# A change to a kernel

A Trainium2 kernel in Tile for eight cores. Each change is traced through the code before it is run; then its result is given, and at the end why.

## The inputs

From the reference program:

~~~python
D_MODEL = 1024
BATCH = 1
SEQ = 1024
DEPTH = 2
N_MIXERS = 2
PLE_DIM = 256
FFN_HIDDEN = ((8 * D_MODEL // 3 + 255) // 256) * 256
DA_HEADS = 8
DA_HEAD_DIM = D_MODEL // (2 * DA_HEADS)
Q_BLOCK = 128
NA_HEADS = 16
NA_HEAD_DIM = D_MODEL // NA_HEADS
GRID_W = 64
NA_KR = 8
NA_KC = 16
NORM_EPS = 1e-6
SUBLN_EPS = 1e-5
kernel_name = "hybrid_diffattn_natten_encoder"
_drawn_inputs = setup_float32
def setup_float32(seed: int = 0) -> dict:
    key = jax.random.key(0)
    ks = jax.random.split(key, 24)
    n_a = (DEPTH + 1) // 2
    n_b = DEPTH // 2
    D, F = D_MODEL, FFN_HIDDEN
    f32 = jnp.float32
    def nrm(k, shape, scale):
        return jax.random.normal(k, shape, f32) * scale
    return {
        "x": nrm(ks[0], (BATCH, SEQ, D), 1.0),
        "p": nrm(ks[1], (DEPTH, BATCH, SEQ, PLE_DIM), 1.0),
        "norm_mix": 1.0 + nrm(ks[2], (DEPTH, D), 0.05),
        "norm_ffn": 1.0 + nrm(ks[3], (DEPTH, D), 0.05),
        "norm_ple": 1.0 + nrm(ks[4], (DEPTH, D), 0.05),
        "norm_final": 1.0 + nrm(ks[5], (D,), 0.05),
        "da_w_qkv": nrm(ks[6], (n_a, D, 3 * D), D ** -0.5),
        "da_w_o": nrm(ks[7], (n_a, D, D), D ** -0.5),
        "da_lambda_q1": nrm(ks[8], (n_a, DA_HEAD_DIM), 0.1),
        "da_lambda_k1": nrm(ks[9], (n_a, DA_HEAD_DIM), 0.1),
        "da_lambda_q2": nrm(ks[10], (n_a, DA_HEAD_DIM), 0.1),
        "da_lambda_k2": nrm(ks[11], (n_a, DA_HEAD_DIM), 0.1),
        "da_subln": 1.0 + nrm(ks[12], (n_a, 2 * DA_HEAD_DIM), 0.05),
        "na_w_qkv": nrm(ks[13], (n_b, D, 3 * D), D ** -0.5),
        "na_b_qkv": nrm(ks[14], (n_b, 3 * D), 0.02),
        "na_rpb": nrm(ks[15], (n_b, NA_HEADS, 2 * NA_KR - 1, 2 * NA_KC - 1), 0.5),
        "na_w_o": nrm(ks[16], (n_b, D, D), D ** -0.5),
        "ffn_w_gate": nrm(ks[17], (DEPTH, D, F), D ** -0.5),
        "ffn_w_up": nrm(ks[18], (DEPTH, D, F), D ** -0.5),
        "ffn_w_down": nrm(ks[19], (DEPTH, F, D), F ** -0.5),
        "ple_w_proj": nrm(ks[20], (DEPTH, PLE_DIM, D), PLE_DIM ** -0.5),
        "ple_w_gate": nrm(ks[21], (DEPTH, D, D), D ** -0.5),
    }
def setup_float32(seed=0):
    import zlib
    import numpy as np
    out = dict(_drawn_inputs(seed))
    spreads = {}
    factors = {'norm_ple': 6.074, 'da_lambda_k1': 8.0, 'da_lambda_q2': 8.0, 'na_b_qkv': 4.336}
    for name, (base, spread) in spreads.items():
        noise = np.random.default_rng([zlib.crc32(name.encode()), seed]).standard_normal(out[name].shape)
        drawn = base * np.exp(spread * noise) if base else spread * noise
        out[name] = __import__('jax').numpy.asarray(drawn.astype(out[name].dtype))
    for name, factor in factors.items():
        out[name] = (out[name] * factor).astype(out[name].dtype)
    return out
def setup_inputs():
    return {k: jnp.asarray(v).astype(jnp.bfloat16) for k, v in setup_float32(0).items()}
~~~

## The kernel

This version passes the check below.

~~~python
import math
from contextlib import ExitStack
import numpy as np
import ml_dtypes
import concourse.bass as bass
from concourse import mybir
BF = mybir.dt.bfloat16
F32 = mybir.dt.float32
AF = mybir.ActivationFunctionType
ALU = mybir.AluOpType
AX = mybir.AxisListType
ALL8 = ("core_a", "core_b", "hbm")
GROUPS = [list(range(8))]
D = 1024
FF = 2816
def input_shard_spec():
    return {
        "x": (None, ALL8, None),
        "p": (None, None, ALL8, None),
        "na_rpb": (None, ALL8, None, None),
    }
def _consts():
    bf = ml_dtypes.bfloat16
    ident = np.eye(128, dtype=np.float32).astype(bf)
    pos = np.arange(1024)
    hi = (pos // 128 * 128).astype(np.float32)
    lo = (pos % 128).astype(np.float32)
    one = np.ones(1024, np.float32)
    qpos = np.stack([0 * one, hi, lo, one, one])
    qpos = np.stack([qpos, qpos], 1).astype(bf)
    kpos = np.zeros((8, 5, 2, 2, 1024), np.float32)
    corr = np.zeros((8, 128, 128), np.float32)
    d = np.arange(128)
    for c in range(8):
        s8 = 8.0 * 2.0 ** (-(c + 1))
        left = np.stack([-s8 * one, -s8 * one, s8 * hi, s8 * lo])
        kpos[c, 0] = 1.0
        kpos[c, 1:, 0] = left[:, None, :]
        kpos[c, 1:, 1] = -left[:, None, :]
        corr[c] = -2.0 * s8 * np.maximum(d[None, :] - d[:, None], 0)
    cols = np.arange(64)
    cs = np.clip(cols - 8, 0, 48)
    ok = (cols[None, :] >= cs[:, None]) & (cols[None, :] < cs[:, None] + 16)
    mask = np.where(ok, 0.0, -1e30).astype(np.float32)
    mask = np.concatenate([mask[::-1], mask[::-1]], 0)
    flip = np.zeros((128, 128), np.float32)
    for hh in range(2):
        for i in range(64):
            flip[hh * 64 + i, hh * 64 + 63 - i] = 1.0
    ident = np.stack([ident, flip.astype(bf)])
    return ident, qpos, kpos.astype(bf), corr.astype(bf), mask.astype(bf)
def kernel(tc, ins, outs):
    nc = tc.nc
    out = outs[0]
    ident_np, qpos_np, kpos_np, corr_np, mask_np = _consts()
    ident_d = nc.inline_tensor(ident_np, name="c_ident")
    qpos_d = nc.inline_tensor(qpos_np, name="c_qpos")
    kpos_d = nc.inline_tensor(kpos_np, name="c_kpos")
    corr_d = nc.inline_tensor(corr_np, name="c_corr")
    mask_d = nc.inline_tensor(mask_np, name="c_mask")
    rpb_pad = nc.dram_tensor("rpb_pad", [30, 128], BF)
    lam_init = 0.8 - 0.6 * math.exp(0.0)
    V, S, G, T, Y = nc.vector, nc.scalar, nc.gpsimd, nc.tensor, nc.sync
    x = ins["x"]
    PSUM = bass.MemoryType.PSUM
    es = ExitStack()
    ET = mybir.EngineType
    ORD = {ET.PE, ET.Activation, ET.DVE, ET.Pool, ET.SP}
    const = es.enter_context(tc.tile_pool(name="const", bufs=1))
    wpool = es.enter_context(tc.tile_pool(name="w", bufs=13))
    acts = es.enter_context(tc.tile_pool(name="acts", bufs=1))
    idf = const.tile([128, 2, 128], BF, name="idf")
    ident, flip = idf[:, 0, :], idf[:, 1, :]
    gnat = [const.tile([n, 128], BF, name=f"gnat{n}") for n in (16, 32)]
    gT = const.tile([128, 3, 2, 8], F32, name="gT")
    neghalf = const.tile([128, 2], F32, name="neghalf")
    G.memset(neghalf[:], -0.5)
    neglam = const.tile([128, 1], F32, name="neglam")
    subl = const.tile([128, 1], F32, name="subl")
    h = acts.tile([128, D], F32, name="h")
    hb = acts.tile([128, D], BF, name="hb")
    hT = acts.tile([128, 8, 128], BF, name="hT")
    xown = acts.tile([128, D], BF, name="xown")
    pps = acts.tile([128, 2, 256], BF, name="pps")
    pT = acts.tile([128, 2, 2, 128], BF, name="pT")
    pp = acts.tile([128, 2, D], BF, name="pp")
    recv = acts.tile([128, 8, 128], BF, name="recv")
    send = acts.tile([128, 8, 128], BF, name="send")
    recv2 = acts.tile([128, 8, 128], BF, name="recv2")
    send2 = acts.tile([128, 8, 128], BF, name="send2")
    aT = acts.tile([128, 22, 128], BF, name="aT")
    gfin = acts.tile([128, D], BF, name="gfin")
    wq1 = acts.tile([128, 8, 3, 128], BF, name="wq1")
    bias = acts.tile([128, 15, 64], BF, name="bias")
    bq = acts.tile([128, 3], F32, name="bq")
    def std(src2d):
        nk = src2d.shape[0] // 128
        def load(gate):
            t = wpool.tile([128, nk, 1024], BF, name="wt", tag="w")
            if gate is not None:
                G.tensor_copy(t[0:1, 0, 0:1], gate)
            Y.dma_start(out=t[:], in_=src2d.rearrange("(k p) c -> p k c", p=128))
            return t
        return load
    def gu_load(layer, c):
        gsrc = ins["ffn_w_gate"][layer].rearrange("(k p) f -> p k f", p=128)
        usrc = ins["ffn_w_up"][layer].rearrange("(k p) f -> p k f", p=128)
        def load(gate):
            t = wpool.tile([128, 8, 512], BF, name="gu", tag="w")
            if gate is not None:
                G.tensor_copy(t[0:1, 0, 0:1], gate)
                G.tensor_copy(t[0:1, 0, 256:257], gate)
            Y.dma_start(out=t[:, :, 0:256], in_=gsrc[:, :, c * 256:(c + 1) * 256])
            Y.dma_start(out=t[:, :, 256:512], in_=usrc[:, :, c * 256:(c + 1) * 256])
            return t
        return load
    def wp_load(gate):
        t = wpool.tile([128, 2, 2, 1024], BF, name="wpt", tag="w")
        Y.dma_start(out=t[:], in_=ins["ple_w_proj"].rearrange("l (k p) c -> p l k c", p=128))
        return t
    plan = [wp_load]
    for layer in range(2):
        w_o = ins["da_w_o"][0] if layer == 0 else ins["na_w_o"][0]
        plan += [std(w_o[i * 512:(i + 1) * 512, :]) for i in range(2)]
        plan += [gu_load(layer, c) for c in range(11)]
        plan += [std(ins["ffn_w_down"][layer, i * 512:min(i * 512 + 512, FF), :]) for i in range(6)]
        plan += [std(ins["ple_w_gate"][layer, i * 512:(i + 1) * 512, :]) for i in range(2)]
    issued = []
    def issue_to(n, gate=None):
        while len(issued) < n:
            issued.append(plan[len(issued)](gate))
            gate = None
    def weight(i):
        issue_to(i + 1)
        return issued[i]
    def rstd(pool, ss, n, eps, tag):
        r = pool.tile([128, n], F32, name=f"rs_{tag}")
        ms = pool.tile([128, n], F32, name=f"ms_{tag}")
        G.tensor_scalar(ms[:], ss, eps, None, ALU.add)
        G.tensor_tensor(r[:], ms[:], neghalf[:, 0:n], ALU.pow)
        return r
    PIECES = [(0, 1), (1, 3), (3, 5), (5, 8)]
    A2A = "R P S F -> S P R F"
    def opened(dsts, n):
        stack = ExitStack()
        cc = stack.enter_context(tc.collective(replica_groups=GROUPS, shared_outs=[d[:] for d in dsts], sems=n))
        return cc, stack
    def alltoall(cc, stack, dst, src):
        cc.remote_dma_broadcast_einops(dst[:], src[:], remote_sem=cc.sems[0], rearrange=A2A)
        cc.wait_inc(cc.sems[0], 16, acquire=[dst[:]])
        stack.close()
    def at(tiles, k, pieces=None):
        for (a, b), t in zip(pieces or PIECES, tiles):
            if k < b:
                return t[:, :, k - a, :]
    def fold(w, a0, a1, layer, eng=None):
        for k in range(8):
            w2 = w[:, k, a0:a1, :].rearrange("p a c -> p (a c)")
            (eng or V).tensor_scalar(w2, w2, gT[:, 0, layer, k:k + 1], None, ALU.mult)
    with tc.tile_pool(name="l0", bufs=1) as l0, \
         tc.tile_pool(name="ps0", bufs=2, space=PSUM) as ps0:
        Q = l0.tile([128, 2, 1024], BF, name="Q")
        K = l0.tile([128, 2, 2, 1024], BF, name="K")
        Vt = l0.tile([128, 8, 132], BF, name="Vt")
        corr = l0.tile([128, 128], BF, name="corr")
        negm = l0.tile([128, 8, 2], BF, name="negm")
        mx = l0.tile([128, 8, 2, 2], F32, name="mx")
        def unit_a(j, i):
            qt, m, hf = 2 * j + (i // 2) % 2, i % 2, i // 4
            e = (qt + 1) * 128
            lo, hi = hf * 512, (hf + 1) * 512
            if j == 0 and i % 3 == 2:
                sa = ps0.tile([128, 512], F32, name="sa", tag="tp", bufs=1)
            else:
                sa = ps0.tile([128, 512], F32, name="sa", tag="sa")
            lhs = Q[0:69, m, qt * 128:e]
            if e < hi:
                b = max(e, lo)
                T.matmul(sa[:, b - lo:512], lhs, K[0:69, 1, m, b:hi], start=True, stop=True)
            if e > lo:
                b = min(e, hi)
                diag = lo < e <= hi
                T.matmul(sa[:, 0:b - lo], lhs, K[0:69, 0, m, lo:b], start=True, stop=not diag)
                if diag:
                    T.matmul(sa[:, b - lo - 128:b - lo], ident, corr[:], start=False, stop=True)
            V.tensor_reduce(mx[:, qt, m, hf:hf + 1], sa[:], AX.X, ALU.max)
        def finish_a(j, red=True):
            if red:
                V.tensor_reduce(negm[:, 2 * j:2 * j + 2, :], mx[:, 2 * j:2 * j + 2], AX.X, ALU.max, negate=True)
            pm = ps0.tile([128, 2, 2, 128], F32, name="pm", tag="tp", bufs=1)
            for m in range(2):
                for q2 in range(2):
                    T.matmul(pm[64:65, m, q2, :], negm[:, 2 * j + q2, m:m + 1], ident, start=True, stop=True)
            S.copy(Q[64:65, :, j * 256:(j + 1) * 256], pm[64:65].rearrange("p m a b -> p m (a b)"))
        with tc.tile_pool(name="l0a", bufs=1) as l0a:
            wq = l0a.tile([128, 8, 3, 128], BF, name="wq")
            xA = [l0a.tile([128, 8, b - a, 128], BF, name=f"xA{a}") for a, b in PIECES]
            xn = l0a.tile([128, D], BF, name="xn")
            ss = l0a.tile([128, 2], F32, name="ss")
            sub_row = l0a.tile([1, 128], BF, name="sub_row")
            lam4 = l0a.tile([128, 4, 64], BF, name="lam4")
            brow = l0a.tile([3, 128], BF, name="brow")
            msk = l0.tile([128, 64], BF, name="msk")
            rp = l0.tile([30, 128], BF, name="rp")
            tab = l0.tile([128, 15, 64], BF, name="tab")
            wsrc = ins["da_w_qkv"][0].rearrange("(k p) c -> p k c", p=128)
            def ld_wq(j):
                q, me = (S, pid_s) if j < 2 else (Y, pid)
                q.dma_start(out=wq[:, :, j, :], in_=wsrc[:, :, bass.ds(me * 128 + j * 1024, 128)])
            with tc.manual_schedule(engines=ORD):
                cc, stack = opened(xA, 4)
                V.memset(ss[:], 0.0)
                S.activation(ss[:], ss[:], AF.Square)
                Y.dma_start(out=xown[:], in_=x[0, :, :])
                Y.dma_start(out=ident, in_=ident_d[0])
                Y.dma_start(out=gnat[0][:], in_=ins["norm_mix"][:, :].rearrange("l (k p) -> (l k) p", p=128))
                pid_s = nc.scalar.partition_id()
                ld_wq(0)
                ld_wq(1)
                pid = nc.sync.partition_id()
                S.activation(xn[:, 0:512], xown[:, 0:512], AF.Square, scale=1.0 / 32, accum_out=ss[:, 0:1])
                V.scalar_tensor_tensor(xn[:, 512:1024], xown[:, 512:1024], 1.0 / 1024, xown[:, 512:1024], ALU.mult, ALU.mult,
                                       accum_out=ss[:, 1:2])
                ms = l0a.tile([128, 1], F32, name="msx")
                V.tensor_scalar(ms[:], ss[:, 1:2], ss[:, 0:1], 1e-6, ALU.add, ALU.add)
                rsx = l0a.tile([128, 1], F32, name="rsx")
                G.tensor_tensor(rsx[:], ms[:], neghalf[:, 0:1], ALU.pow)
                tpg = ps0.tile([128, 16], BF, name="tpg", tag="tp", bufs=1)
                T.transpose(tpg[:], gnat[0][:], ident[0:16, 0:16])
                S.copy(gT[:, 0].rearrange("p l k -> p (l k)"), tpg[:])
                wm = ps0.tile([128, 512], F32, name="wm", tag="tp", bufs=1)
                def warm_x(n):
                    for i in range(n):
                        T.matmul(wm[:, 0:256], ident, xown[:, 0:256], start=True, stop=True)
                warm_x(4)
                for i, (a, b) in enumerate(PIECES):
                    cs = slice(a * 128, b * 128)
                    V.tensor_scalar(xn[:, cs], xown[:, cs], rsx[:], None, ALU.mult)
                    tpx = ps0.tile([128, b - a, 128], BF, name=f"tpx{i}", tag=("po", "po", "sa", "sa")[i])
                    for k in range(a, b):
                        T.transpose(tpx[:, k - a, :], xn[:, k * 128:(k + 1) * 128], ident)
                    if i == 1:
                        S.copy(hT[:, a:b, :], tpx[:])
                    else:
                        V.tensor_copy(hT[:, a:b, :], tpx[:])
                    cc.remote_dma_broadcast_einops(xA[i][:], hT[:, a:b, :], remote_sem=cc.sems[i],
                                                   repeat="R p k t -> S p R k t")
                for i in range(4):
                    cc.wait_inc(cc.sems[i], 16, acquire=[xA[i][:]])
                stack.close()
                V.memset(wq[0:1, 0, 2, 0:1], 0.0)
                ld_wq(2)
                Y.dma_start(out=Q[64:69, :, :], in_=qpos_d[:, :, :])
                Y.dma_start(out=K[64:69, :, :, :], in_=kpos_d[bass.ds(pid, 1)].squeeze(0))
                Y.dma_start(out=corr[:], in_=corr_d[bass.ds(pid, 1)].squeeze(0))
                Y.dma_start(out=sub_row[:], in_=ins["da_subln"][:, :])
                for i, nm in enumerate(("da_lambda_q1", "da_lambda_k1", "da_lambda_q2", "da_lambda_k2")):
                    Y.dma_start(out=lam4[:, i, :], in_=ins[nm][0].partition_broadcast(128))
                Y.dma_start(out=pps[:], in_=ins["p"][:, 0, :, :].rearrange("l t c -> t l c"))
                Y.dma_start(out=msk[:], in_=mask_d[:, :])
                for j in range(3):
                    Y.dma_start(out=brow[j:j + 1, :], in_=ins["na_b_qkv"][:, bass.ds(pid * 128 + j * 1024, 128)])
                for i, nm in enumerate(("norm_ffn", "norm_ple")):
                    Y.dma_start(out=gnat[1][i * 16:(i + 1) * 16, :],
                                in_=ins[nm][:, :].rearrange("l (k p) -> (l k) p", p=128))
                Y.dma_start(out=flip, in_=ident_d[1])
                issue_to(3)
                w1src = ins["na_w_qkv"][0].rearrange("(k p) c -> p k c", p=128)
                for j in range(3):
                    Y.dma_start(out=wq1[:, :, j, :], in_=w1src[:, :, bass.ds(pid * 128 + j * 1024, 128)])
                Y.dma_start(out=gfin[:], in_=ins["norm_final"][:].partition_broadcast(128))
                issue_to(11)
                warm_x(6)
                pqs = {}
                for n in range(2):
                    pqs[0, n] = ps0.tile([128, 512], F32, name="pq", tag="sb", bufs=3)
                for n in range(2):
                    pqs[1, n] = ps0.tile([128, 512], F32, name="pk", tag="po")
                def mm_qk(j, n, i):
                    for k in range(*PIECES[i]):
                        T.matmul(pqs[j, n][:], wq[:, k, j, :], at(xA, k)[:, n * 4:(n + 1) * 4, :],
                                 start=(k == 0), stop=(k == 7))
                def ev_q(n):
                    cs = slice(n * 512, (n + 1) * 512)
                    for m in range(2):
                        S.copy(Q[0:64, m, cs], pqs[0, n][m * 64:(m + 1) * 64, :])
                def ev_k(n):
                    cs = slice(n * 512, (n + 1) * 512)
                    V.tensor_copy(K[0:64, 0, 0, cs], pqs[1, n][0:64, :])
                    S.copy(K[0:64, 0, 1, cs], pqs[1, n][64:128, :])
                def dup_k(n):
                    cs = slice(n * 512, (n + 1) * 512)
                    for m in range(2):
                        V.tensor_copy(K[0:64, 1, m, cs], K[0:64, 0, m, cs])
                pvs = {}
                def mm_v(tt):
                    n = tt // 4
                    if tt % 4 == 0:
                        pvs[n] = ps0.tile([128, 4, 128], F32, name="pv", tag="sb", bufs=3)
                    for k in range(8):
                        T.matmul(pvs[n][:, tt % 4, :], at(xA, k)[:, tt, :], wq[:, k, 2, :],
                                 start=(k == 0), stop=(k == 7))
                    if tt % 4 == 3:
                        S.copy(Vt[:, n * 4:(n + 1) * 4, 0:128], pvs[n][:])
                V.memset(Vt[:, :, 128:129], 1.0)
                fold(wq, 0, 2, 0)
                for i in range(3):
                    for j, n in ((0, 0), (1, 0), (1, 1), (0, 1)):
                        mm_qk(j, n, i)
                fold(wq, 2, 3, 0)
                mm_qk(0, 0, 3)
                ev_q(0)
                mm_qk(1, 0, 3)
                ev_k(0)
                dup_k(0)
                mm_qk(1, 1, 3)
                ev_k(1)
                mm_qk(0, 1, 3)
                unit_a(0, 0)
                unit_a(0, 1)
                dup_k(1)
                ev_q(1)
                unit_a(0, 2)
                for i in range(5):
                    mm_v(i)
                    unit_a(0, 3 + i)
                V.tensor_reduce(negm[:, 0:2, :], mx[:, 0:2], AX.X, ALU.max, negate=True)
                mm_v(5)
                mm_v(6)
                finish_a(0, False)
                unit_a(1, 0)
                mm_v(7)
                unit_a(1, 1)
                ldot = l0a.tile([128, 2, 64], F32, name="ldot")
                lsum = l0a.tile([128, 2], F32, name="lsum")
                l4 = lam4[:].rearrange("p (a b) d -> p a b d", b=2)
                V.tensor_tensor(ldot[:], l4[:, :, 0, :], l4[:, :, 1, :], ALU.mult)
                V.tensor_reduce(lsum[:], ldot[:], AX.X, ALU.add)
                lexp = l0a.tile([128, 2], F32, name="lexp")
                S.activation(lexp[:], lsum[:], AF.Exp)
                V.tensor_tensor(neglam[:], lexp[:, 1:2], lexp[:, 0:1], ALU.subtract)
                V.tensor_scalar(neglam[:], neglam[:], -lam_init, None, ALU.add)
                tpg2 = ps0.tile([128, 32], BF, name="tpg2", tag="tp", bufs=1)
                T.transpose(tpg2[:], gnat[1][:], ident[0:32, 0:32])
                S.copy(gT[:, 1:3].rearrange("p a l k -> p (a l k)"), tpg2[:])
                tpsb = ps0.tile([128, 8], BF, name="tpsb", tag="tp", bufs=1)
                T.transpose(tpsb[:, 0:1], sub_row[:], ident[0:1, 0:1])
                T.transpose(tpsb[:, 4:7], brow[:], ident[0:3, 0:3])
                S.activation(subl[:], tpsb[:, 0:1], AF.Copy, scale=1.0 - lam_init)
                V.tensor_copy(bq[:], tpsb[:, 4:7])
                V.tensor_scalar(bq[:, 0:1], bq[:, 0:1], 0.125, None, ALU.mult)
                G.memset(rp[:], 0.0)
                G.dma_start(out=rp[:, 48:79], in_=ins["na_rpb"][0].rearrange("h a b -> (h a) b"))
                G.dma_start(out=rpb_pad[:, :], in_=rp[:])
                for hh in range(2):
                    G.dma_start(out=tab[hh * 64:(hh + 1) * 64],
                                in_=bass.AP(rpb_pad, hh * 15 * 128, [[1, 64], [128, 15], [1, 64]]))
        with tc.tile_pool(name="l0p", bufs=1) as l0p, tc.tile_pool(name="l0s", bufs=3) as l0s:
            PT = [l0p.tile([128, 8, 2, 256], BF, name=f"PT{i}") for i in range(2)]
            def unit_b(j, kt):
                sb = ps0.tile([128, 2, 256], F32, name="sb", tag="sb", bufs=3)
                qa, qb = 2 * j, 2 * j + 1
                ks = slice(kt * 128, (kt + 1) * 128)
                q0 = j * 256
                for m in range(2):
                    o = sb[:, m, :]
                    KL, KR = K[0:69, 0, m, ks], K[0:69, 1, m, ks]
                    if kt > qb:
                        T.matmul(o, KR, Q[0:69, m, q0:q0 + 256], start=True, stop=True)
                    elif kt < qa:
                        T.matmul(o, KL, Q[0:69, m, q0:q0 + 256], start=True, stop=True)
                    elif kt == qa:
                        T.matmul(o, KL, Q[0:69, m, q0:q0 + 256], start=True, stop=False)
                        T.matmul(o[:, 0:128], corr[:], ident, start=False, stop=True)
                    else:
                        T.matmul(o[:, 0:128], KR, Q[0:69, m, q0:q0 + 128], start=True, stop=True)
                        T.matmul(o[:, 128:256], KL, Q[0:69, m, q0 + 128:q0 + 256], start=True, stop=False)
                        T.matmul(o[:, 128:256], corr[:], ident, start=False, stop=True)
                S.activation(PT[j % 2][:, kt], sb[:], AF.Exp, scale=0.125)
            pos = {}
            def av_start(j):
                for q2 in range(2):
                    if j < 3:
                        po = ps0.tile([128, 2, 132], F32, name="po", tag="po")
                        pos[j, q2] = [po[:, m, :] for m in range(2)]
                    else:
                        pos[j, q2] = [ps0.tile([128, 132], F32, name=f"po{m}", tag=("sa", "po")[q2])[:] for m in range(2)]
            def av_mm(j, q2, m, kt):
                T.matmul(pos[j, q2][m][:, 0:129], PT[j % 2][:, kt, m, q2 * 128:(q2 + 1) * 128], Vt[:, kt, 0:129],
                         start=(kt == 0), stop=(kt == 7))
            st = {}
            def fin(j, i, q2s=(0, 1)):
                late = j >= 2
                if i == 0 and q2s[0] == 0:
                    st["r"] = l0s.tile([128, 2, 2], F32, name="r")
                    st["o2"] = l0s.tile([128, 2, 128], F32, name="o2")
                    st["o1"] = l0s.tile([128, 2, 129], F32, name="o1")
                    V.memset(st["o1"][:, :, 128:129], (128 * 1e-5) ** 0.5)
                    st["oss"] = l0s.tile([128, 2], F32, name="oss")
                    st["rs"] = l0s.tile([128, 2], F32, name="rs")
                    st["on"] = l0s.tile([128, 2, 129], BF, name="on")
                r, o2, o1, oss, rs, on = (st[k] for k in ("r", "o2", "o1", "oss", "rs", "on"))
                if i == 4:
                    c = slice(q2s[0], q2s[-1] + 1)
                    G.tensor_tensor(rs[:, c], oss[:, c], neghalf[:, 0:len(q2s)], ALU.pow)
                for q2 in q2s:
                    if i == 0:
                        for m in range(2):
                            V.reciprocal(r[:, q2, m:m + 1], pos[j, q2][m][:, 128:129])
                    if i == 1:
                        V.tensor_scalar(o2[:, q2, :], pos[j, q2][1][:, 0:128], r[:, q2, 1:2], neglam[:], ALU.mult, ALU.mult)
                    if i == 2:
                        V.scalar_tensor_tensor(o1[:, q2, 0:128], pos[j, q2][0][:, 0:128], r[:, q2, 0:1], o2[:, q2, :], ALU.mult, ALU.add)
                    if i == 3:
                        if j == 2:
                            V.scalar_tensor_tensor(on[:, q2, :], o1[:, q2, :], 1.0 / 128, o1[:, q2, :], ALU.mult, ALU.mult,
                                                   accum_out=oss[:, q2:q2 + 1])
                        else:
                            S.activation(on[:, q2, :], o1[:, q2, :], AF.Square, scale=128 ** -0.5, accum_out=oss[:, q2:q2 + 1])
                    if i == 5:
                        V.tensor_scalar(on[:, q2, 0:128], o1[:, q2, 0:128], rs[:, q2:q2 + 1], None, ALU.mult)
                if i == 6:
                    tpo = ps0.tile([128, len(q2s), 128], BF, name="tpo", tag="tp", bufs=1)
                    for q2 in q2s:
                        T.transpose(tpo[:, q2 - q2s[0], :], on[:, q2, 0:128], ident)
                    dst = send[:, 2 * j + q2s[0]:2 * j + q2s[-1] + 1, :]
                    if late:
                        V.tensor_scalar(dst, tpo[:], subl[:], None, ALU.mult)
                    else:
                        S.activation(dst, tpo[:], AF.Copy, scale=subl[:])
            def av_tail(j, i):
                if i == 0:
                    for q2 in range(2):
                        av_mm(j, q2, 0, 7)
                for kt in range(8):
                    av_mm(j, i, 1, kt)
            FIN = {2: (0, 1), 3: (2,), 4: (3,), 5: (4,), 6: (5,), 7: (6,)}
            def periods():
                for j in range(3):
                    for i in range(8):
                        unit_b(j, i)
                        if i < 6:
                            unit_a(j + 1, i + 2)
                        elif j < 2:
                            unit_a(j + 2, i - 6)
                        if i == 5:
                            V.tensor_reduce(negm[:, 2 * j + 2:2 * j + 4, :], mx[:, 2 * j + 2:2 * j + 4], AX.X, ALU.max, negate=True)
                        if j > 0 and i < 2:
                            av_tail(j - 1, i)
                        if j > 0:
                            for f in FIN.get(i, ()):
                                fin(j - 1, f)
                        if i == 6:
                            finish_a(j + 1, False)
                        if i == 4:
                            av_start(j)
                        if i >= 4:
                            for kt in ((0, 1), (2, 3), (4, 5), (6,))[i - 4]:
                                for q2 in range(2):
                                    av_mm(j, q2, 0, kt)
            def pt_tr(l):
                tpp = ps0.tile([128, 2, 128], BF, name="tpp", tag="tp", bufs=1)
                for k in range(2):
                    T.transpose(tpp[:, k, :], pps[:, l, k * 128:(k + 1) * 128], ident)
                V.tensor_copy(pT[:, l], tpp[:])
            def pp_mm(l, n):
                ppp = ps0.tile([128, 512], F32, name="ppp", tag="sb", bufs=3)
                for k in range(2):
                    T.matmul(ppp[:], pT[:, l, k, :], wp[:, l, k, n * 512:(n + 1) * 512], start=(k == 0), stop=(k == 1))
                S.activation(pp[:, l, n * 512:(n + 1) * 512], ppp[:], AF.Copy, scale=0.5)
            def warm0(n):
                wt = ps0.tile([128, 512], F32, name="warm0", tag="sb", bufs=3)
                for i in range(n):
                    T.matmul(wt[:], ident, xown[:, 0:512], start=True, stop=True)
            wp = weight(0)
            cc, stack = opened([recv], 1)
            with tc.manual_schedule(engines=ORD):
                periods()
                for i in range(8):
                    unit_b(3, i)
                    if i < 2:
                        av_tail(2, i)
                    for f in FIN.get(i, ()):
                        fin(2, f)
                    if i in (2, 3):
                        pt_tr(i - 2)
                    if i == 2:
                        av_start(3)
                    if i >= 2:
                        for m in range(2):
                            av_mm(3, 0, m, i - 2)
                    if i >= 5:
                        for kt in (2 * i - 10, 2 * i - 9):
                            for m in range(2):
                                av_mm(3, 1, m, kt)
                for q2 in range(2):
                    for kt in (6, 7):
                        for m in range(2):
                            av_mm(3, q2, m, kt)
                for q2 in range(2):
                    for f in range(4):
                        fin(3, f, (q2,))
                    fin(3, 4, (q2,))
                for n in range(3):
                    pp_mm(n // 2, n % 2)
                warm0(3)
                for q2 in range(2):
                    for f in (5, 6):
                        fin(3, f, (q2,))
                pp_mm(1, 1)
                warm0(8)
                fold(wq1, 0, 3, 1)
                V.tensor_tensor(bias[:], tab[:], msk[:].unsqueeze(1).to_broadcast([128, 15, 64]), ALU.add)
    alltoall(cc, stack, recv, send)
    with tc.manual_schedule(engines=ORD):
        issue_to(13, gate=recv[0:1, 0, 0:1])
    ps = es.enter_context(tc.tile_pool(name="ps2", bufs=3, space=PSUM))
    wk = es.enter_context(tc.tile_pool(name="wk", bufs=2))
    def tr_half(src_bf, hf, gi, layer):
        tp = ps.tile([128, 4, 128], BF, name="tph", tag="tp")
        for k in range(4):
            kk = hf * 4 + k
            T.transpose(tp[:, k, :], src_bf[:, kk * 128:(kk + 1) * 128], ident)
        V.tensor_tensor(hT[:, hf * 4:(hf + 1) * 4, :], tp[:],
                        gT[:, gi, layer, hf * 4:(hf + 1) * 4].unsqueeze(2).to_broadcast([128, 4, 128]), ALU.mult)
    def warm(n):
        wt = ps.tile([128, 512], F32, name="warm", tag="tp")
        for i in range(n):
            T.matmul(wt[:], ident, xown[:, 0:512], start=True, stop=True)
    def half(n):
        return slice(n * 512, (n + 1) * 512)
    def sq_half(ss2, n, scale):
        junk = wk.tile([128, 512], BF, name="junk2")
        S.activation(junk[:], hb[:, half(n)], AF.Square, scale=scale, accum_out=ss2[:, n:n + 1])
    def rstd2(ss2, eps, tag):
        ms = wk.tile([128, 1], F32, name="ms")
        V.tensor_scalar(ms[:], ss2[:, 1:2], ss2[:, 0:1], eps, ALU.add, ALU.add)
        r = wk.tile([128, 1], F32, name=f"rs_{tag}")
        G.tensor_tensor(r[:], ms[:], neghalf[:, 0:1], ALU.pow)
        return ms, r
    def residual(lhs, nk, wts, resid, gi, layer):
        ss2 = wk.tile([128, 2], F32, name="ss2")
        prs = [ps.tile([128, 512], F32, name="pr", tag="acc", bufs=2) for n in range(2)]
        both = nk - 6 if nk > 8 else 0
        def mm(n, k):
            T.matmul(prs[n][:], lhs(k), wts(k, half(n)), start=(k == 0), stop=(k == nk - 1))
        for k in range(both):
            for n in range(2):
                mm(n, k)
        for n in range(2):
            cut = nk - 3 if n else nk
            for k in range(both, cut):
                mm(n, k)
            if n:
                tr_half(hb, 0, gi, layer)
                for k in range(cut, nk):
                    mm(n, k)
            V.tensor_tensor(hb[:, half(n)], prs[n][:], resid[:, half(n)], ALU.add)
            sq_half(ss2, n, 1.0 / 16)
        tr_half(hb, 1, gi, layer)
        ms, rh = rstd2(ss2, 4e-6, "b")
        return prs, ms, rh
    def update_h(prs, resid):
        for n in range(2):
            V.tensor_tensor(h[:, half(n)], prs[n][:], resid[:, half(n)], ALU.add)
    P1C = [(i * 256, (i + 1) * 256) for i in range(4)]
    def block_tail(layer, mixT, resid, pre):
        base = 1 + 21 * layer
        wo = [weight(base + i) for i in range(2)]
        with tc.manual_schedule(engines=ORD):
            if layer:
                warm(10)
            prs, ms, rh = residual(lambda k: mixT[:, k, :], 8, lambda k, cs: wo[k // 4][:, k % 4, cs], resid, 1, layer)
            r2 = wk.tile([128, 1], F32, name="r2h")
            V.reciprocal(r2[:], ms[:])
            update_h(prs, resid)
        for c0 in range(0, 11, 2):
            cc = [c for c in (c0, c0 + 1) if c < 11]
            gu = [weight(base + 2 + c) for c in cc]
            pgs = [ps.tile([128, 512], F32, name="pg", tag="mm") for c in cc]
            order = [(i, k) for kh in (0, 4) for i in range(len(cc)) for k in range(kh, kh + 4)] if c0 == 0 else \
                    [(i, k) for i in range(len(cc)) for k in range(8)]
            for i, k in order:
                T.matmul(pgs[i][:], hT[:, k, :], gu[i][:, k, :], start=(k == 0), stop=(k == 7))
            for i, c in enumerate(cc):
                pg = pgs[i]
                th = wk.tile([128, 256], F32, name="th")
                S.activation(th[:], pg[:, 0:256], AF.Tanh, scale=rh[:])
                gs = wk.tile([128, 256], F32, name="gs")
                V.scalar_tensor_tensor(gs[:], th[:], 1.0, pg[:, 0:256], ALU.add, ALU.mult)
                a = wk.tile([128, 256], BF, name="a")
                V.scalar_tensor_tensor(a[:], gs[:], r2[:], pg[:, 256:512], ALU.mult, ALU.mult)
                tpa = ps.tile([128, 2, 128], BF, name="tpa", tag="tp")
                for q in range(2):
                    T.transpose(tpa[:, q, :], a[:, q * 128:(q + 1) * 128], ident)
                S.activation(aT[:, 2 * c:2 * c + 2, :], tpa[:], AF.Copy, scale=2.0)
        wd = [weight(base + 13 + i) for i in range(6)]
        hq = wk.tile([128, D], F32, name="hq", bufs=1)
        V.tensor_tensor(hq[:], h[:], pp[:, layer, :], ALU.add)
        cc = pre()
        region = ExitStack()
        region.enter_context(tc.manual_schedule(engines=ORD))
        prs, ms, rh = residual(lambda k: aT[:, k, :], 22, lambda k, cs: wd[k // 4][:, k % 4, cs], h, 2, layer)
        for n in range(2):
            V.tensor_tensor(h[:, half(n)], prs[n][:], hq[:, half(n)], ALU.add)
        wg = [weight(base + 19 + i) for i in range(2)]
        pzs = [ps.tile([128, 512], F32, name="pz", tag="mm") for n in range(2)]
        for kh, n in ((0, 0), (0, 1), (1, 0), (1, 1)):
            for k in range(kh * 4, kh * 4 + 4):
                T.matmul(pzs[n][:], hT[:, k, :], wg[k // 4][:, k % 4, half(n)], start=(k == 0), stop=(k == 7))
        ss3 = wk.tile([128, 3], F32, name="ss3")
        tz = wk.tile([128, D], BF, name="tz", bufs=1)
        gz = wk.tile([128, D], BF, name="gz", bufs=1)
        new = hb if layer == 0 else h
        parts = ((0, 512), (512, 768), (768, 1024)) if layer else P1C
        def gate_act(i):
            a, b = parts[i]
            n = a // 512
            S.activation(tz[:, a:b], pzs[n][:, a - n * 512:b - n * 512], AF.Tanh, scale=rh[:])
            V.tensor_tensor(gz[:, a:b], tz[:, a:b], pp[:, layer, a:b], ALU.mult)
            V.tensor_tensor(new[:, a:b], gz[:, a:b], h[:, a:b], ALU.add)
        def gate_sq(i):
            a, b = parts[i]
            S.activation(tz[:, a:b], new[:, a:b], AF.Square, scale=1.0 / 32, accum_out=ss3[:, i:i + 1])
        def add_ms():
            V.tensor_scalar(ms[:], ss3[:, 1:2], ss3[:, 0:1], 1e-6, ALU.add, ALU.add)
        ms = wk.tile([128, 1], F32, name="ms")
        if layer == 0:
            for i in range(4):
                gate_act(i)
            def rest():
                for i in range(2):
                    S.activation(tz[:, half(i)], new[:, half(i)], AF.Square, scale=1.0 / 32, accum_out=ss3[:, i:i + 1])
                ms2 = wk.tile([128, 1], F32, name="ms2")
                V.tensor_scalar(ms2[:], ss3[:, 1:2], ss3[:, 0:1], 1e-6, ALU.add, ALU.add)
                rs = wk.tile([128, 1], F32, name="rs_m")
                G.tensor_tensor(rs[:], ms2[:], neghalf[:, 0:1], ALU.pow)
                return rs
            def update():
                for n in range(2):
                    V.tensor_tensor(h[:, half(n)], gz[:, half(n)], h[:, half(n)], ALU.add)
            return rest, update, region, cc
        gate_act(0)
        gate_sq(0)
        gate_act(1)
        gate_act(2)
        gate_sq(1)
        gate_sq(2)
        add_ms()
        if layer == 1:
            return ms, ss3, region, cc
    with tc.tile_pool(name="l1", bufs=1) as l1, tc.tile_pool(name="l1s", bufs=5) as l1s:
        P1 = [(0, 2), (2, 4), (4, 6), (6, 8)]
        hA = [l1.tile([128, 8, b - a, 128], BF, name=f"hA{a}") for a, b in P1]
        rsA = l1.tile([128, 8, 129], F32, name="rsA")
        rsS = l1.tile([128, 129], F32, name="rsS")
        ones = l1.tile([128, 128], BF, name="ones")
        G.memset(ones[:], 1.0)
        rest, update, region, (cc, stack) = block_tail(0, recv, xown, lambda: opened(hA + [rsA], 5))
        issue_to(25)
        bflat = bias[:].rearrange("p a b -> p (a b)")
        if True:
            for i, (a, b) in enumerate(P1):
                tpx = ps.tile([128, 2, 128], BF, name="tpx", tag="tp")
                for k in range(a, b):
                    T.transpose(tpx[:, k - a, :], hb[:, k * 128:(k + 1) * 128], ident)
                S.copy(hT[:, a:b, :], tpx[:])
                cc.remote_dma_broadcast_einops(hA[i][:], hT[:, a:b, :], remote_sem=cc.sems[i],
                                               repeat="R p k t -> S p R k t")
            warm(8)
            rs = rest()
            rhi = l1.tile([128, 2], BF, name="rhi")
            V.tensor_copy(rhi[:, 0:1], rs[:])
            V.tensor_tensor(rhi[:, 1:2], rs[:], rhi[:, 0:1], ALU.subtract)
            rhf = l1.tile([128, 2], F32, name="rhf")
            V.tensor_copy(rhf[:], rhi[:])
            dhl = l1.tile([128, 2, 128], BF, name="dhl")
            for i in range(2):
                V.tensor_scalar(dhl[:, i, :], ident, rhf[:, i:i + 1], None, ALU.mult)
            prs = ps.tile([128, 128], F32, name="prs", tag="tp")
            for i in range(2):
                T.matmul(prs[:], ones[:], dhl[:, i, :], start=(i == 0), stop=(i == 1))
            V.tensor_copy(rsS[:, 0:128], prs[:])
            V.tensor_copy(rsS[:, 128:129], rs[:])
            cc.remote_dma_broadcast_einops(rsA[:], rsS[:], remote_sem=cc.sems[4], repeat="R p f -> S p R f")
            for i in range(4):
                cc.wait_inc(cc.sems[i], 16, acquire=[hA[i][:]])
            cc.wait_inc(cc.sems[4], 16, acquire=[rsA[:]])
            stack.close()
        update()
        QB = l1.tile([128, 16, 2, 64], BF, name="QB")
        V.memset(QB[:], 0.0)
        issue_to(34, gate=hA[3][0:1, 0, 0, 0:1])
        KT = l1.tile([128, 1024], BF, name="KT")
        pqs = [ps.tile([128, 512], F32, name="pq1", tag="mm") for n in range(2)]
        pks = [ps.tile([128, 512], F32, name="pk1", tag="acc", bufs=2) for n in range(2)]
        for a, b in P1:
            for n in range(2):
                rr = slice(n * 4, (n + 1) * 4)
                for j, p in ((0, pqs[n]), (1, pks[n])):
                    for k in range(a, b):
                        T.matmul(p[:], wq1[:, k, j, :], at(hA, k, P1)[:, rr, :], start=(k == 0), stop=(k == 7))
        for n in range(2):
            rr = slice(n * 4, (n + 1) * 4)
            tqk = wk.tile([128, D], F32, name="hq", bufs=1) if n == 0 else l1.tile([128, D], F32, name="tqk")
            tq, tk = tqk[:, 0:512], tqk[:, 512:1024]
            V.tensor_tensor(tq.rearrange("p (r t) -> p r t", t=128), pqs[n][:].rearrange("p (r t) -> p r t", t=128), rsA[:, rr, 0:128], ALU.mult)
            for hh in range(2):
                hs = slice(hh * 64, (hh + 1) * 64)
                S.activation(QB[hs, n * 8:(n + 1) * 8, hh, :], tq[hs, :].rearrange("p (a b) -> p a b", b=64),
                             AF.Identity, bias=bq[hs, 0:1], scale=0.125)
            V.tensor_tensor(tk.rearrange("p (r t) -> p r t", t=128), pks[n][:].rearrange("p (r t) -> p r t", t=128), rsA[:, rr, 0:128], ALU.mult)
            V.tensor_scalar(KT[:, n * 512:(n + 1) * 512], tk, bq[:, 1:2], None, ALU.add)
        VE = l1.tile([128, 8, 128], BF, name="VE")
        VO = l1.tile([128, 8, 128], BF, name="VO")
        def make_v(t4):
            pv = ps.tile([128, 4, 128], F32, name="pv1", tag="tp")
            for t in range(4):
                tt = t4 * 4 + t
                for k in range(8):
                    T.matmul(pv[:, t, :], at(hA, k, P1)[:, tt, :], wq1[:, k, 2, :], start=(k == 0), stop=(k == 7))
            t0 = t4 * 4
            V.tensor_tensor(VE[:, t0:t0 + 4, :], pv[:], rsA[:, t0:t0 + 4, 128:129].to_broadcast([128, 4, 128]), ALU.mult)
            V.tensor_copy(VO[0:64, t0:t0 + 4, :], VE[64:128, t0:t0 + 4, :])
            if t4 == 0:
                V.tensor_copy(VO[64:128, 0:3, :], VE[0:64, 1:4, :])
            else:
                V.tensor_copy(VO[64:128, 3:7, :], VE[0:64, 4:8, :])
        cc, stack = opened([recv2], 1)
        s2 = send2[:].rearrange("p a b -> p (a b)")
        sps, Ps, sms, PTs, po = {}, {}, {}, {}, {}
        def first(r):
            return min(max(r - 4, 0), 8)
        def st_s(r):
            r0 = first(r)
            ro = (r0 - r + 7) * 64
            sp = ps.tile([128, 512], F32, name="sp", tag="mm")
            T.matmul(sp[:], QB[:, r].rearrange("p a b -> p (a b)"), KT[:, r0 * 64:r0 * 64 + 512], start=True, stop=False)
            T.matmul(sp[:], flip, bflat[:, ro:ro + 512], start=False, stop=True)
            nm = l1s.tile([128, 1], F32, name="nm")
            V.tensor_reduce(nm[:], sp[:], AX.X, ALU.max, negate=True)
            nms[r], sps[r] = nm, sp
        nms = {}
        def st_e(r):
            Ps[r] = l1s.tile([128, 512], BF, name="P")
            sms[r] = l1s.tile([128, 1], F32, name="sm")
            S.activation(Ps[r][:], sps[r][:], AF.Exp, bias=nms[r][:], accum_out=sms[r][:])
        dgs = {}
        def st_d(r):
            ri_ = l1s.tile([128, 1], F32, name="rinv")
            V.reciprocal(ri_[:], sms[r][:])
            dgs[r] = l1s.tile([128, 128], BF, name="dg")
            G.tensor_scalar(dgs[r][:], ident, ri_[:], None, ALU.mult)
        pts = {}
        def st_t(r):
            pts[r] = ps.tile([128, 4, 128], F32, name="ptp", tag="tp")
            for c in range(4):
                T.matmul(pts[r][:, c, :], Ps[r][:, c * 128:(c + 1) * 128], dgs[r][:], start=True, stop=True)
        def st_c(r):
            PTs[r] = l1s.tile([128, 4, 128], BF, name="PTs")
            if r % 5 in (1, 3):
                V.tensor_copy(PTs[r][:], pts[r][:])
            else:
                S.copy(PTs[r][:], pts[r][:])
        def st_av(r):
            r0 = first(r)
            r8, ri = r // 8, r % 8
            if ri == 0:
                po[r8] = ps.tile([128, 512], F32, name="po1", tag="acc", bufs=2)
            for hh in range(2):
                hs = slice(hh * 64, (hh + 1) * 64)
                for c in range(4):
                    vv = VE[:, r0 // 2 + c, hs] if r0 % 2 == 0 else VO[:, (r0 - 1) // 2 + c, hs]
                    T.matmul(po[r8][hs, ri * 64:(ri + 1) * 64], vv, PTs[r][:, c, hs], start=(c == 0), stop=(c == 3))
            if ri == 7:
                V.tensor_scalar(s2[:, r8 * 512:(r8 + 1) * 512], po[r8][:], bq[:, 2:3], None, ALU.add)
        for i in range(22):
            if i < 16:
                st_s(i)
            if i < 2:
                make_v(i)
            if 0 <= i - 1 < 16:
                st_d(i - 1)
            if 0 <= i - 3 < 16:
                st_t(i - 3)
                st_c(i - 3)
            if i < 16:
                st_e(i)
            if 0 <= i - 5 < 16:
                st_av(i - 5)
        region.close()
        alltoall(cc, stack, recv2, send2)
    fin_p = es.enter_context(tc.tile_pool(name="fin", bufs=1))
    of = fin_p.tile([128, 2, 512], BF, name="of")
    o3 = out[0].rearrange("(r p) f -> p r f", p=128)
    oall = [fin_p.tile([128, 8, 512], BF, name=f"oall{n}") for n in range(2)]
    ms, ss3, region, (cc, stack) = block_tail(1, recv2, h, lambda: opened(oall, 2))
    hg = fin_p.tile([128, D], F32, name="hg")
    V.tensor_tensor(hg[:, 0:512], h[:, 0:512], gfin[:, 0:512], ALU.mult)
    ms2 = wk.tile([128, 1], F32, name="ms2")
    V.tensor_scalar(ms2[:], ss3[:, 2:3], ms[:], None, ALU.add)
    rs = wk.tile([128, 1], F32, name="rs_z")
    G.tensor_tensor(rs[:], ms2[:], neghalf[:, 0:1], ALU.pow)
    V.tensor_tensor(hg[:, 512:1024], h[:, 512:1024], gfin[:, 512:1024], ALU.mult)
    V.tensor_scalar(of[:, 0, :], hg[:, half(0)], rs[:], None, ALU.mult)
    S.activation(of[:, 1, :], hg[:, half(1)], AF.Copy, scale=rs[:])
    region.close()
    for n in range(2):
        cc.remote_dma_broadcast_einops(oall[n][:], of[:, n, :], remote_sem=cc.sems[n], repeat="R p f -> S p R f")
    for n in range(2):
        cc.wait_inc(cc.sems[n], 16, acquire=[oall[n][:]])
    stack.close()
    for n in range(2):
        nc.sync.dma_start(out=o3[:, :, half(n)], in_=oall[n][:])
    es.close()
~~~

## The check

Each version is built for the chip and then run in the instruction-level simulator with its race detector on. The run must end, and the outputs must be finite and agree with the reference within bounds. A version can fail by a data race, a semaphore race, a deadlock, NaN or inf, wrong values, a read of memory that it has not written, or a refusal by the build. The simulator fills memory that was never written with NaN and refuses most reads of bytes that still belong to an earlier tile. Tile gives a tile its slot at its first write; tiles of one tag take their slots in the order in which the code first writes them, while other ready work may be reordered; a deadlock over slots is found when the kernel is built.

## Change 1, to the kernel above

~~~diff
--- before.py
+++ after.py
@@ -340,15 +340,6 @@
                 S.activation(lexp[:], lsum[:], AF.Exp)
                 V.tensor_tensor(neglam[:], lexp[:, 1:2], lexp[:, 0:1], ALU.subtract)
                 V.tensor_scalar(neglam[:], neglam[:], -lam_init, None, ALU.add)
-                tpg2 = ps0.tile([128, 32], BF, name="tpg2", tag="tp", bufs=1)
-                T.transpose(tpg2[:], gnat[1][:], ident[0:32, 0:32])
-                S.copy(gT[:, 1:3].rearrange("p a l k -> p (a l k)"), tpg2[:])
-                tpsb = ps0.tile([128, 8], BF, name="tpsb", tag="tp", bufs=1)
-                T.transpose(tpsb[:, 0:1], sub_row[:], ident[0:1, 0:1])
-                T.transpose(tpsb[:, 4:7], brow[:], ident[0:3, 0:3])
-                S.activation(subl[:], tpsb[:, 0:1], AF.Copy, scale=1.0 - lam_init)
-                V.tensor_copy(bq[:], tpsb[:, 4:7])
-                V.tensor_scalar(bq[:, 0:1], bq[:, 0:1], 0.125, None, ALU.mult)
                 G.memset(rp[:], 0.0)
                 G.dma_start(out=rp[:, 48:79], in_=ins["na_rpb"][0].rearrange("h a b -> (h a) b"))
                 G.dma_start(out=rpb_pad[:, :], in_=rp[:])
@@ -407,7 +398,11 @@
                     if i == 0:
                         for m in range(2):
                             V.reciprocal(r[:, q2, m:m + 1], pos[j, q2][m][:, 128:129])
-                    if i == 1:
+                    if i == 1 and q2 == 1 and j < 3:
+                        r2 = l0s.tile([128, 1], F32, name="r2")
+                        V.tensor_scalar(r2[:], r[:, q2, 1:2], neglam[:], None, ALU.mult)
+                        S.activation(o2[:, q2, :], pos[j, q2][1][:, 0:128], AF.Copy, scale=r2[:])
+                    elif i == 1:
                         V.tensor_scalar(o2[:, q2, :], pos[j, q2][1][:, 0:128], r[:, q2, 1:2], neglam[:], ALU.mult, ALU.mult)
                     if i == 2:
                         V.scalar_tensor_tensor(o1[:, q2, 0:128], pos[j, q2][0][:, 0:128], r[:, q2, 0:1], o2[:, q2, :], ALU.mult, ALU.add)
@@ -434,11 +429,24 @@
                         av_mm(j, q2, 0, 7)
                 for kt in range(8):
                     av_mm(j, i, 1, kt)
+            def small():
+                tpg2 = ps0.tile([128, 32], BF, name="tpg2", tag="tp", bufs=1)
+                T.transpose(tpg2[:], gnat[1][:], ident[0:32, 0:32])
+                S.copy(gT[:, 1:3].rearrange("p a l k -> p (a l k)"), tpg2[:])
+                tpsb = ps0.tile([128, 8], BF, name="tpsb", tag="tp", bufs=1)
+                T.transpose(tpsb[:, 0:1], sub_row[:], ident[0:1, 0:1])
+                T.transpose(tpsb[:, 4:7], brow[:], ident[0:3, 0:3])
+                S.activation(subl[:], tpsb[:, 0:1], AF.Copy, scale=1.0 - lam_init)
+                V.tensor_copy(bq[:], tpsb[:, 4:7])
+                V.tensor_scalar(bq[:, 0:1], bq[:, 0:1], 0.125, None, ALU.mult)
             FIN = {2: (0, 1), 3: (2,), 4: (3,), 5: (4,), 6: (5,), 7: (6,)}
             def periods():
                 for j in range(3):
                     for i in range(8):
                         unit_b(j, i)
+                        if j > 0:
+                            for f in FIN.get(i, ()):
+                                fin(j - 1, f)
                         if i < 6:
                             unit_a(j + 1, i + 2)
                         elif j < 2:
@@ -447,9 +455,8 @@
                             V.tensor_reduce(negm[:, 2 * j + 2:2 * j + 4, :], mx[:, 2 * j + 2:2 * j + 4], AX.X, ALU.max, negate=True)
                         if j > 0 and i < 2:
                             av_tail(j - 1, i)
-                        if j > 0:
-                            for f in FIN.get(i, ()):
-                                fin(j - 1, f)
+                        if j == 0 and i == 3:
+                            small()
                         if i == 6:
                             finish_a(j + 1, False)
                         if i == 4:
~~~

### Trace

1. Hunks in order.
 - Hunk 1 deletes, from the `l0a` block, two `tp` PSUM tiles (`tpg2`, `tpsb`), three transposes, and the writes of `gT[:, 1:3]`, `subl` and `bq`.
 - Hunk 2 sends `o2` for `q2 == 1, j < 3` to the ScalarE, with a new `l0s` tile `r2`.
 - Hunk 3 defines `small()` with the deleted lines.
 - Hunk 4 runs `fin(j - 1, f)` straight after `unit_b`.
 - Hunk 5 removes the old `fin` site and calls `small()` at `j == 0 and i == 3`.

2. Hunk 2, operands. `r2` is `[128, 1]` F32, written by VectorE from `r[:, 1, 1:2]` and `neglam`. The ScalarE computes Copy with `scale=r2[:]`, reading fp32 PSUM and writing SBUF. The Trainium skill's page on ScalarE allows a per-partition pointer scale and a PSUM input. `r` is written at `i == 0` of the same `fin` step, before `r2`. The product `po * (r * neglam)` equals the old one up to rounding. At j = 3 the old branch remains.

3. Hunk 4, order. `FIN` has keys 2 to 7 only, and `av_tail(j - 1, i)` runs at i = 0 and 1. At j = 1, i = 2, `fin(0, 0)` therefore still follows every `av_mm` of period 0. At i = 7, `fin(0, 6)` takes a `tp` tile after `finish_a(2)` at i = 6, as before. At i = 4, `av_start(1)` still follows the last readers of `po`, which are at i = 2 and 3. Nothing is taken before it is written.

4. The `tp` tag with one buffer, around `small()`. Order: `finish_a(0, False)` in `l0a`, then `tpg2`, `tpsb`, then `pm` of `finish_a(1)` at j = 0, i = 6. `unit_a(1, ...)` takes `sa`, because the `tp` branch needs j == 0. Each `tp` tile has its readers on ScalarE or VectorE ahead of the next. No cycle arises on this tag.

5. Consumers of the moved results. `subl` is first read by `fin(0, 6)` at j = 1, i = 7. `gT[:, 1:3]` is first read in `tr_half` of `block_tail`, and `bq` in layer 1. All come after j = 0, i = 3. The writes exist under the same names.

6. Sources of the moved reads. `gnat[1]` and `ident` live in `const`. The other two do not: `sub_row = l0a.tile([1, 128], ...)` and `brow = l0a.tile([3, 128], ...)`. `small()` runs inside `with tc.tile_pool(name="l0p", bufs=1) as l0p, tc.tile_pool(name="l0s", bufs=3) as l0s`, after the `l0a` block has closed. By contrast `tab` and `msk`, read late by `bias`, are allocated from `l0`. Two accessors thus fall outside their tiles' pool.

7. Does the closed pool's space get claimed before those reads? `l0p` and `l0s` are the next pools opened where `l0a` ended. `unit_b(0, 0)` writes `PT[0]`, as do `unit_b(0, 1)` to `unit_b(0, 3)`, all before `small()` in the manual order. A tile's release depends on all its accessors, so the release of `sub_row` and `brow` waits for the transposes in `small()`.

8. If `l0p` must wait for that release: `S.activation(PT[0][:, 0], ...)` waits for `l0a`. Behind it `sb` has three buffers, so `unit_b(0, 3)` needs the first `sb` back from that activation. On the PE, the transposes of `small()` stand after `unit_b(0, 3)`. The activation then waits for a transpose that waits behind a matmul that waits for the activation: a cycle.

9. Could the bytes miss each other instead? With 32-byte padding and equal bases, `sub_row` starts at 6144 + 16384 + 2048 + 32 = 24608. `l0p` takes 16384, and three `l0s` sets of 32 + 1024 + 1056 + 32 + 32 + 544 + 32 take 8256, ending at 24640. The `PT` bytes 0 to 16383 lie under `wq` and the `xA` tiles. Only the tail of the `l0s` sets would reach `sub_row`, and `l0s` is written from j = 1 on. So a byte-by-byte allocator could let the reads through; one that frees whole pools, or rejects a dead tile, would not. The printed lines do not show which.

10. Weighing. The `fin` reordering, the `tp` chain and `r2` hold. The riskiest access is the read of `sub_row` and `brow` after their pool is closed, with `PT` claiming that pool's space earlier in a fixed order. The likeliest result is a slot cycle found while building; a refused stale read is next, and a pass remains possible through step 9.

Verdict before the run: it deadlocks (chance of passing: 27 in 100).

### Result

The version deadlocked.

~~~text
concourse.bass_interp.DeadlockException: Deadlock detected!
Tile sb_509 (needed by I-510, InstMatmult from kernel.py::360) is waiting for a slot of tag 'sb' (without tag= or offset=, a tile's tag is its name) of pool 'ps0' (bufs=3); all of that tag's slots are held by sb_480, sb_490, sb_502.
If the tiles on a line above must be live at the same time, raise bufs= for their tag or give some of them another tag.
Core 0, ins I-467, BassTilePoolBoundary (release boundary of pool l0a) from kernel.py::195 deadlocked waiting for instruction I-520, InstMatmult from kernel.py::437 to complete in instruction I-467
Core 0, ins I-467, BassTilePoolBoundary (release boundary of pool l0a) from kernel.py::195 deadlocked waiting for instruction I-521, InstMatmult from kernel.py::438 to complete in instruction I-467
Core 0, ins I-468, BassTilePoolBoundary (alloc boundary of pool l0p) from kernel.py::349 deadlocked waiting for instruction I-467, BassTilePoolBoundary (release boundary of pool l0a) from kernel.py::195 to complete in instruction I-468
Core 0, ins I-471, BassTilePoolBoundary (alloc boundary of pool l0s) from kernel.py::349 deadlocked waiting for instruction I-467, BassTilePoolBoundary (release boundary of pool l0a) from kernel.py::195 to complete in instruction I-471
Core 0, ins I-485, InstActivation from kernel.py::370 deadlocked waiting for instruction I-468, BassTilePoolBoundary (alloc boundary of pool l0p) from kernel.py::349 to complete in instruction I-485
Core 0, ins I-497, InstActivation from kernel.py::370 deadlocked waiting for instruction I-468, BassTilePoolBoundary (alloc boundary of pool l0p) from kernel.py::349 to complete in instruction I-497
Core 0, ins I-497, InstActivation from kernel.py::370 deadlocked waiting for instruction I-485, InstActivation from kernel.py::370 to start in instruction I-497
Core 0, ins I-505, InstActivation from concourse/kernels/
~~~

## Trying a fix

Steps 6 and 8 found it: I-520 and I-521 are the transposes of `sub_row` and `brow`; I-467 releases `l0a`, I-468 allocates `l0p`, I-485 is an Exp, and `sb_509` is the fourth `sb`. The message is cut. Both tiles need a pool that outlives `small()`: `l0`.

~~~diff
--- before.py
+++ after.py
@@ -198,7 +198,7 @@
             xn = l0a.tile([128, D], BF, name="xn")
             ss = l0a.tile([128, 2], F32, name="ss")
-            sub_row = l0a.tile([1, 128], BF, name="sub_row")
+            sub_row = l0.tile([1, 128], BF, name="sub_row")
             lam4 = l0a.tile([128, 4, 64], BF, name="lam4")
-            brow = l0a.tile([3, 128], BF, name="brow")
+            brow = l0.tile([3, 128], BF, name="brow")
             msk = l0.tile([128, 64], BF, name="msk")
             rp = l0.tile([30, 128], BF, name="rp")
~~~

With both tiles in `l0`, no instruction of `small()` holds the release of `l0a`, so the Exp activations can return the `sb` slots. The move adds 512 bytes to `l0` and takes them from `l0a`, whose remaining 25760 bytes still exceed the 24640 of `l0p` and `l0s`, so the peak stays. The `tp` chain and the order of `fin` show no second cycle; a hidden fault in the ScalarE branch is the remaining risk. Chance of passing: 92 in 100.

The patched version passed the check.

The run confirms that the patched version builds and gives right outputs in the simulator; it was not run on a chip. The patch cures the fault for the check and keeps the whole change. It gives up 512 bytes per partition, held until `l0` closes instead of `l0a`. `const` would also serve. `r2` on the ScalarE and the new `fin` place passed only together with the rest, so neither is proven alone.

## Why change 1 failed

The release boundary of a pool waits for every accessor of its tiles, and by default the alloc boundaries of the next pools on its bytes wait for that release; the message shows both waits. In the passing kernel the transposes of `sub_row` and `brow` stood inside the `l0a` block, ahead of every `unit_b`, so no first write into `PT` stood before them in the TensorE's wait chain.

On a chip. The build stops while the instructions are being ordered, so no program exists and nothing reaches a chip.

The trace in hindsight. The forecast of a deadlock was right. Steps 6 to 8 decided it, and they hold.

Step 1 is false in its hunks: the diff prints four, with `small()` and the new `fin` site both in the third, and the removal of the old `fin` site and the call of `small()` in the fourth. Nothing in the forecast turns on that.

Step 9 has its byte counts right, but its suggestion that a byte-by-byte allocator "could let the reads through" does not apply: the message shows boundaries of whole pools. The patched version retains the `r2`, `fin` and `tp` changes and passed, which agrees with steps 2 to 5 as far as the simulator shows.

To carry over. When instructions move past the end of a pool's block, list the pool of every tile they read or write; a late accessor holds that pool's release, and by default the first writers of the next pool on its bytes wait for it. The build deadlocks where, in a fixed order, that accessor in turn waits for one of those writers, directly or through its queue and the slots of another tag.
